# A change to a kernel

A Trainium2 kernel in Tile. Each change is traced through the code before it is run; then its result is given, and at the end why.

## The inputs

From the reference program:

~~~python
D_MODEL = 1024
BATCH = 1
SEQ = 128
DEPTH = 2
DEC_BATCH = 1
DEC_SEQ = 256
PAST_LEN = 128
GRID_W = 64
CHUNK = 128
N_GROUPS_A = 4
D_A = D_MODEL
N_HEADS = 8
HEAD_DIM = D_MODEL // (2 * N_HEADS)
V_DIM = 2 * HEAD_DIM
ATTN_W = N_HEADS * V_DIM
D_FF = ((8 * D_MODEL // 3 + 127) // 128) * 128
IN_W = 2 * D_A + 3 * ATTN_W + 2 * D_MODEL
N_MOD = 9
ROPE_THETA = 10000.0
Q_BLOCK = 128
EPS = 1e-6
kernel_name = 'hybrid_dit_gmlp_diffattn_step'
_first_inputs = setup_inputs
_narrow_inputs = setup_inputs
~~~

The reference program's inputs, by name, type and shape:

~~~text
x_prompt: float32 [1, 128, 1024]
x_sample: float32 [1, 256, 1024]
cache_k: float32 [1, 2, 128, 8, 128]
cache_v: float32 [1, 2, 128, 8, 128]
c: float32 [1, 1024]
c_ctx: float32 [1024]
w_mod: float32 [2, 1024, 9216]
b_mod: float32 [2, 9216]
g_norm: float32 [2, 3, 1024]
ffn1_w13: float32 [2, 1024, 5632]
ffn1_w2: float32 [2, 2816, 1024]
w_in: float32 [2, 1024, 7168]
sgu_gain: float32 [2, 1024]
w_spatial: float32 [2, 4, 128, 128]
b_spatial: float32 [2, 4, 128]
lam: float32 [2, 4, 64]
subln_gain: float32 [2, 128]
w_branch_a: float32 [2, 1024, 1024]
w_branch_b: float32 [2, 1024, 1024]
w_out: float32 [2, 1024, 1024]
ffn2_w13: float32 [2, 1024, 5632]
ffn2_w2: float32 [2, 2816, 1024]
g_final: float32 [1024]
~~~

## The kernel

This version passes the check below. Parts that the changes do not touch are left out, as marked.

~~~python
import math
from contextlib import ExitStack
import concourse.bass as bass
import concourse.tile as tile
from concourse import mybir
from concourse.masks import make_identity
from concourse._compat import with_exitstack
F32 = mybir.dt.float32
F32R = mybir.dt.float32r
AF = mybir.ActivationFunctionType
ALU = mybir.AluOpType
AX = mybir.AxisListType
P = 128
# ... lines 14 to 20 stand in the diff
GRID_W = 64
EPS = 1e-6
SWAP16 = [(i + 16) % 32 for i in range(32)]
# ... lines 24 to 30 stand in the diff
    tc: tile.TileContext,
    a: dict,
):
    nc = tc.nc
    T, V, S, G = nc.tensor, nc.vector, nc.scalar, nc.gpsimd
    cp = ctx.enter_context(tc.tile_pool(name="cp", bufs=1))
    sp = ctx.enter_context(tc.tile_pool(name="sp", bufs=1))
    pp = ctx.enter_context(tc.tile_pool(name="pp", bufs=1, space=bass.MemoryType.PSUM))
    def ps_mm():
        return pp.tile([P, 512], F32, tag="mm", name="mm", bufs=4)
    def tmp(w=NT):
        return sp.tile([P, w], F32, tag="t", name="t", bufs=4)
    def tiny(w, tag="y"):
        return sp.tile([P, w], F32, tag=tag, name=tag, bufs=6)
    ident = cp.tile([P, P], F32, name="ident")
    ones = cp.tile([P, P], F32, name="ones")
    epst = cp.tile([P, 1], F32, name="epst")
    nhalf = cp.tile([P, 4], F32, name="nhalf")
    cos_t = cp.tile([P, 256], F32, name="cos_t")
    sin_t = cp.tile([P, 256], F32, name="sin_t")
    cond = cp.tile([P, KD, 2], F32, name="cond")
    scond = cp.tile([P, KD, 32], F32, name="scond")
    bmod = cp.tile([P, DEPTH, 9, KD], F32, name="bmod")
    gnorm = cp.tile([P, DEPTH, 3, KD], F32, name="gnorm")
    sgain = cp.tile([P, DEPTH, KD], F32, name="sgain")
    sublng = cp.tile([P, DEPTH], F32, name="sublng")
    gfin = cp.tile([P, KD], F32, name="gfin")
    neglam = cp.tile([P, DEPTH], F32, name="neglam")
    modT = cp.tile([P, DEPTH, 9, KD, 2], F32, name="modT")
    amod = cp.tile([P, 3, KD, 2], F32, name="amod")
    x = cp.tile([P, KD, NT], F32, name="x")
    h_hi = cp.tile([P, KD, NT], F32R, name="h_hi")
    h_lo = cp.tile([P, KD, NT], F32R, name="h_lo")
    def slot(i, shape, dt=F32):
        return sp.tile(shape, dt, tag=f"S{i}", name=f"S{i}")
# ... lines 66 to 68 left out
    class Job:
        def __init__(self, keys, gen, mods=(), pre=None):
            self.first = len(chunks)
            chunks.extend(keys)
            self.n = len(keys)
            self.gen = gen
            self.mods = mods
            jobs.append(self)
    raw_of = {}
# ... lines 78 to 83 stand in the diff
        def see(key):
            if key not in seen:
                seen.add(key)
                order.append(key)
        for j in jobs:
            for m in j.mods:
                see(m)
            if j.n:
                lim = min(len(chunks), j.first + max(j.n, 1) + W_BUFS - 1)
                if j.n > W_BUFS:
                    lim = min(len(chunks), j.first + W_BUFS)
                while upto < lim:
                    see(chunks[upto][:-1])
                    upto += 1
                while upto < min(len(chunks), j.first + j.n + W_BUFS - 1):
                    see(chunks[upto][:-1])
                    upto += 1
    def dram_of(key):
        ap = a[key[0]]
        for i in key[1:]:
            ap = ap[i]
        return ap
    def load_next():
        while st["loaded"] < len(order) and st["loaded"] < st["done"] + RAW_BUFS:
            key = order[st["loaded"]]
            t = sp.tile([P, 2048], F32, tag="raw", name="raw", bufs=RAW_BUFS)
            nc.sync.dma_start(out=t, in_=dram_of(key))
            raw_of[key] = t
# ... lines 112 to 118 stand in the diff
        while st["split"] <= c:
            i = st["split"]
            key = chunks[i]
            half = key[-1]
            raw = raw_of[key[:-1]][:, half * 1024:(half + 1) * 1024]
            hi = sp.tile([P, 1024], F32R, tag="whi", name="whi", bufs=W_BUFS)
            lo = sp.tile([P, 1024], F32R, tag="wlo", name="wlo", bufs=W_BUFS)
            S.activation(out=hi, in_=raw, func=AF.Copy)
            V.tensor_tensor(out=lo, in0=raw, in1=hi.bitcast(F32), op=ALU.subtract)
            split_of[i] = (hi, lo)
            st["split"] += 1
            if half == 1:
                pair_done(key[:-1])
    def w_get(c):
        split_upto(c + W_BUFS - 1)
        return split_of.pop(c)
    bg = []
    def run_bg(n=1):
        for _ in range(n):
            if bg:
                bg.pop(0)()
    def step():
        while True:
# ... lines 142 to 154 left out
    def fill(n):
        for _ in range(n):
            if not step():
                return
    def run_until(job_index):
        while st["job"] < job_index or (st["job"] == job_index and st["cur"] is not None):
            if not step():
                return
    def mm3(ps, w_hi, w_lo, r_hi, r_lo, first, last):
        T.matmul(ps, lhsT=w_hi, rhs=r_hi, start=first, stop=False)
        T.matmul(ps, lhsT=w_lo, rhs=r_hi, start=False, stop=False)
        T.matmul(ps, lhsT=w_hi, rhs=r_lo, start=False, stop=last)
    def col_job(key, rhs, evac):
        def gen(c):
            hi, lo = w_get(c)
            ps = ps_mm()
            r_hi, r_lo = rhs()
            for kt in range(KD):
                sl = slice(kt * P, (kt + 1) * P)
                mm3(ps[:, :NT], hi[:, sl], lo[:, sl], r_hi[:, kt, :], r_lo[:, kt, :], kt == 0, kt == KD - 1)
                yield
            evac(ps[:, :NT])
        Job([key], gen)
    def group_job(keys, rhs, evacs, make):
        def gen(c):
# ... lines 180 to 184 left out
            for kt in range(KD):
# ... lines 186 to 189 left out
                sl = slice(kt * P, (kt + 1) * P)
# ... lines 191 to 196 left out
    def tokmajor_job(keys, lhs, evac, mods=None):
        state = {}
        def mk(i):
            def gen(c):
# ... lines 201 to 204 left out
                for k2 in range(2):
                    kt = 2 * i + k2
                    sl = slice(k2 * 512, (k2 + 1) * 512)
                    for j in range(3):
                        ts_ = slice(j * P, (j + 1) * P)
                        ps = state["ps"][j]
                        first, last = kt == 0, kt == KD - 1
                        T.matmul(ps, lhsT=l_hi[:, kt, ts_], rhs=hi[:, sl], start=first, stop=False)
                        T.matmul(ps, lhsT=l_hi[:, kt, ts_], rhs=lo[:, sl], start=False, stop=False)
                        T.matmul(ps, lhsT=l_lo[:, kt, ts_], rhs=hi[:, sl], start=False, stop=last)
                        if j == 0:
                            yield
                        elif j == 1:
                            yield
                        else:
                            yield
                            yield
# ... lines 222 to 224 left out
            return gen
        for i in range(4):
            Job([keys[i]], mk(i))
            if mods:
                mods.put()
    def split_act(dst_hi, dst_lo, src):
        S.activation(out=dst_hi, in_=src, func=AF.Copy)
# ... lines 232 to 238 stand in the diff
            key = ("w_mod", l, pc, j)
            raw = raw_of[key]
            for k2 in range(2):
                kt = 2 * j + k2
                for c in range(4):
                    T.matmul(
                        ps[32 * c:32 * c + 32, :],
                        lhsT=scond[:, kt, :],
                        rhs=raw[:, k2 * 1024 + c * 256:k2 * 1024 + (c + 1) * 256],
                        start=kt == 0, stop=kt == KD - 1,
                        tile_position=(0, 32 * c),
                    )
            pair_done(key)
            yield
        m = tmp(256)
        S.activation(out=m, in_=ps, func=AF.Copy)
        yield
        tp = big[:, 1, :256].rearrange("p (f c n) -> p f c n", f=2, c=4)
        for f in range(2):
            T.transpose(out=big[:, 1, f * P:(f + 1) * P], in_=m[:, f * P:(f + 1) * P], identity=ident)
        dst = modT[:, l, pc].rearrange("p (c f) n -> p c f n", f=2)
        b = bmod[:, l, pc].rearrange("p (c f) -> p c f", f=2)
        for f in range(2):
# ... lines 262 to 288 stand in the diff
            for _ in range(n):
                if not self.todo:
                    return
                go, ks = self.take()
                def gen(c, go=go):
                    go()
                    return iter(())
                Job([], gen, mods=ks)
        def rest(self):
            self.put(len(self.todo))
# ... lines 299 to 305 stand in the diff
        S.activation(out=sq, in_=x[:, dt, :], func=AF.Square)
        if dt < KD - 1:
            V.tensor_tensor(out=nst["acc"], in0=nst["acc"], in1=sq, op=ALU.add)
        else:
            nst["last"] = sq
    def rsqrt(v, w, E):
        r = tiny(w, "yr")
        e = tiny(w, "ye")
        G.tensor_tensor(out=r, in0=v, in1=nhalf[:, 0:w], op=ALU.pow)
        E.tensor_tensor(out=e, in0=v, in1=r, op=ALU.mult)
        if E is G:
            G.tensor_tensor(out=e, in0=e, in1=r, op=ALU.mult)
            G.tensor_scalar(out=e, in0=e, scalar1=-0.5, scalar2=1.5, op0=ALU.mult, op1=ALU.add)
            G.tensor_tensor(out=r, in0=e, in1=r, op=ALU.mult)
        else:
            E.scalar_tensor_tensor(out=e, in0=e, scalar=-0.5, in1=r, op0=ALU.mult, op1=ALU.mult)
            E.scalar_tensor_tensor(out=r, in0=e, scalar=1.5, in1=r, op0=ALU.add, op1=ALU.mult)
        return r
    def norm_stats0():
        nst["st"] = pp.tile([P, 2, 3, 2], F32, tag="ms", name="ms")
        for j in range(3):
            sl = slice(j * P, (j + 1) * P)
# ... lines 328 to 331 left out
    def norm_stats():
        stt = nst["st"]
        for j in range(3):
            sl = slice(j * P, (j + 1) * P)
# ... lines 336 to 340 left out
    def norm_bcast():
        r = nst["r"]
        rb = pp.tile([P, NT], F32, tag="ms", name="ms")
        dg = tmp()
        for j in range(3):
            sl = slice(j * P, (j + 1) * P)
# ... lines 347 to 395 left out
        Job([], gen, mods=[k for _, ks in steps for k in ks])
# ... lines 397 to 402 left out
    def ffn(l, i, w13, w2, mods, first=3):
        g_hi, g_lo = {}, {}
        pc_sh, pc_gt = 3 * i, 3 * i + 2
        def g_tile(f):
            b = f // 8
            if b not in g_hi:
                g_hi[b] = slot(2 * b, [P, 8, NT], F32R)
                g_lo[b] = slot(2 * b + 1, [P, 8, NT], F32R)
            return g_hi[b][:, f % 8, :], g_lo[b][:, f % 8, :]
        s_of = {}
        def gate_evac(f):
            def e(ps):
                s = tmp()
                S.activation(out=s, in_=ps, func=AF.Silu)
                s_of[f] = s
            return e
        def up_evac(f):
            def e(ps):
                s = s_of.pop(f)
                hi, lo = g_tile(f)
                V.tensor_tensor(out=s, in0=s, in1=ps, op=ALU.mult)
                split_act(hi, lo, s)
            return e
        keys, evs = [], []
        for f in range(NFF):
            keys += [(w13, l, f, 0), (w13, l, f, 1)]
            evs += [gate_evac(f), up_evac(f)]
# ... lines 430 to 438 stand in the diff
                hi, lo = w_get(c)
                for t in range(8):
                    dt, kt = divmod(ci * 8 + t, NFF)
                    if kt == 0:
                        pst["ps"] = ps_mm()
                    ps = pst["ps"]
                    sl = slice(t * P, (t + 1) * P)
                    a_hi, a_lo = g_tile(kt)
                    mm3(ps[:, :NT], hi[:, sl], lo[:, sl], a_hi, a_lo, kt == 0, kt == NFF - 1)
                    yield
                    if kt == NFF - 1:
                        update_x(l, pc_gt, dt, ps[:, :NT])
# ... lines 451 to 456 stand in the diff
        def u_evac(f):
            def e(ps):
                if "u" not in m:
                    m["u"] = slot(0, [P, KD, NT])
                S.activation(out=m["u"][:, f, :], in_=ps, func=AF.Gelu_apprx_tanh)
            return e
        def zv_evac(hf):
            def e(j, ps):
                if "zv" not in m:
                    m["zv"] = slot(1, [P, 3, D])
                    m["ssq"] = tiny(6, "ys")
                z = m["zv"][:, j, hf * 512:(hf + 1) * 512]
                S.activation(out=z, in_=ps, func=AF.Gelu_apprx_tanh)
                S.activation(out=ps, in_=z, func=AF.Square, accum_out=m["ssq"][:, 2 * j + hf:2 * j + hf + 1])
            return e
        def sgu_prep():
            m["ws"] = sp.tile([P, 4, P], F32, tag="e", name="ws", bufs=2)
# ... lines 474 to 486 stand in the diff
            V.tensor_tensor(out=v, in0=q[:, :, 0], in1=q[:, :, 1], op=ALU.add)
            V.tensor_scalar(out=v, in0=v, scalar1=1.0 / D, scalar2=EPS, op0=ALU.mult, op1=ALU.add)
            m["r"] = rsqrt(v, 3, G)
        def sgu_scale(j):
            V.tensor_scalar(
                out=m["zv"][:, j, :], in0=m["zv"][:, j, :], scalar1=m["r"][:, j:j + 1],
                scalar2=None, op0=ALU.mult)
        def sgu_block(cb):
            def f():
                if "a" not in m:
                    m["a"] = (slot(2, [P, KD, NT], F32R), slot(3, [P, KD, NT], F32R))
                ps = pp.tile([P, 3, P], F32, tag="tp", name="tp")
                g = cb // 2
                for j in range(3):
                    T.matmul(
                        ps[:, j, :], lhsT=m["zv"][:, j, cb * P:(cb + 1) * P], rhs=m["ws"][:, g, :],
                        start=True, stop=True)
                t = tmp()
                V.scalar_tensor_tensor(
                    out=t.rearrange("p (j q) -> p j q", j=3), in0=ps, scalar=sgain[:, l, cb:cb + 1],
                    in1=m["bb"][:, g:g + 1, :].to_broadcast([P, 3, P]), op0=ALU.mult, op1=ALU.add)
                V.tensor_tensor(out=t, in0=t, in1=m["u"][:, cb, :], op=ALU.mult)
                split_act(m["a"][0][:, cb, :], m["a"][1][:, cb, :], t)
            return f
# ... lines 511 to 531 stand in the diff
                    m["v"] = slot(1, [P, 3, D])
                sl = slice(hf * 512, (hf + 1) * 512)
                if j == 1:
# ... lines 535 to 565 stand in the diff
            return e
        def wk(pair, half):
            return ("w_in", l, pair, half)
        prep = lambda: sgu_prep()
        Job([], lambda c: iter_once(prep))
        group_job([wk(0, 0), wk(0, 1), wk(1, 0)], rhs_h, [u_evac(f) for f in range(3)], make_h(l, 1, SH2))
        def push_sgu():
            bg.append(sgu_norm)
            bg.append(lambda: (sgu_scale(0), sgu_scale(1)))
            bg.append(lambda: (sgu_scale(2), sgu_block(0)()))
            for cb in range(1, KD):
                bg.append(sgu_block(cb))
        col_job(wk(1, 1), rhs_h, u_evac(3))
        tokmajor_job([wk(4, 0), wk(4, 1), wk(5, 0), wk(5, 1)], rhs_h, zv_evac(0), mods)
        tokmajor_job([wk(6, 0), wk(6, 1), wk(7, 0), wk(7, 1)], rhs_h, zv_evac(1), mods)
        Job([], lambda c: iter_once(push_sgu))
# ... lines 582 to 590 stand in the diff
        mods.rest()
        att_start = len(jobs)
        side = []
        for f in range(0, KD, 2):
            side.append(("ga", f))
            side.append(("ba", f))
        PER = 27
# ... lines 598 to 606 stand in the diff
                kind, f = side.pop(0)
                for d in range(2):
                    if kind == "ga":
                        col_job(wk(20 + f // 2, d), rhs_h, gate_evac(0, f + d))
                    else:
                        col_job(("w_branch_a", l, f // 2, d), a_rhs, a_evac(f + d))
            pos += 16
        att_end = len(jobs)
        def rhs_b():
            return m["b"]
        def rhs_m():
            return m["mg"]
        for f in range(0, KD, 2):
            for d in range(2):
                col_job(wk(24 + f // 2, d), rhs_h, gate_evac(1, f + d))
            for d in range(2):
                col_job(("w_branch_b", l, f // 2, d), rhs_b, b_evac(f + d))
        for f in range(KD):
            col_job(("w_out", l, f // 2, f % 2), rhs_m, lambda ps, f=f: update_x(l, GT2, f, ps))
        units = [(h, j) for h in range(NH) for j in range(3)]
# ... lines 627 to 643 stand in the diff
            e = sp.tile([P, 2, NT], F32, tag="e", name="e", bufs=2)
            z = tiny(2, "yz")
            for i in range(2):
                S.activation(
                    out=e[:, i, 0:nk], in_=sc[:, i, 0:nk], func=AF.Exp, scale=0.125,
                    bias=mx[:, i:i + 1], accum_out=z[:, i:i + 1])
            us[n] = dict(e=e, z=z, nk=nk)
        def phase_c(n):
            u = us[n]
            e, z, nk = u["e"], u["z"], u["nk"]
            c = tiny(1, "yc")
            V.reciprocal(out=c, in_=z[:, 1:2])
            V.scalar_tensor_tensor(
                out=c, in0=z[:, 0:1], scalar=neglam[:, l:l + 1], in1=c, op0=ALU.mult, op1=ALU.mult)
            V.scalar_tensor_tensor(
                out=e[:, 0, 0:nk], in0=e[:, 1, 0:nk], scalar=c, in1=e[:, 0, 0:nk], op0=ALU.mult, op1=ALU.add)
        def phase_t(n):
            u = us[n]
            nk = u["nk"]
            tp = pp.tile([P, NT], F32, tag="tp", name="tp")
            for b in range(nk // P):
                sl = slice(b * P, (b + 1) * P)
                T.transpose(out=tp[:, sl], in_=u["e"][:, 0, sl], identity=ident)
            at = sp.tile([P, NT], F32, tag="at", name="at", bufs=1)
            S.activation(out=at[:, 0:nk], in_=tp[:, 0:nk], func=AF.Copy)
            u["at"] = at
        def phase_p(n):
            h, j = units[n]
# ... lines 672 to 681 stand in the diff
            junk = tmp(P)
            ms = tiny(1, "yo")
            S.activation(out=junk, in_=o, func=AF.Square, scale=1.0 / math.sqrt(P), accum_out=ms)
            z2 = tiny(1, "y2")
            G.tensor_tensor(out=z2, in0=u["z"][:, 0:1], in1=u["z"][:, 0:1], op=ALU.mult)
            G.tensor_scalar(out=z2, in0=z2, scalar1=EPS, scalar2=None, op0=ALU.mult)
            G.tensor_tensor(out=z2, in0=z2, in1=ms, op=ALU.add)
            u["r"] = rsqrt(z2, 1, G)
            u["o"] = o
        def phase_o(n):
            u = us[n]
            ob = tmp(P)
            S.activation(out=ob, in_=u["o"], func=AF.Copy, scale=u["r"])
            u["ob"] = ob
        def phase_x(n):
            h, j = units[n]
            u = us.pop(n)
            if "b" not in m:
                m["b"] = (slot(4, [P, KD, NT], F32R), slot(5, [P, KD, NT], F32R))
            tp = pp.tile([P, P], F32, tag="ms", name="ms")
            T.transpose(out=tp, in_=u["ob"], identity=ident)
            js = slice(j * P, (j + 1) * P)
            hi, lo = m["b"][0][:, h, js], m["b"][1][:, h, js]
            S.activation(out=hi, in_=tp, func=AF.Copy, scale=sublng[:, l:l + 1])
            V.scalar_tensor_tensor(
                out=lo, in0=tp, scalar=sublng[:, l:l + 1], in1=hi.bitcast(F32), op0=ALU.mult, op1=ALU.subtract)
        def attention():
# ... lines 709 to 726 stand in the diff
                if n >= 2:
                    phase_x(n - 2)
                if 1 <= n <= nu:
                    phase_p(n - 1)
                fill(2)
            run_until(att_end)
        return att_start, attention
# ... lines 734 to 748 stand in the diff
            make_h(0, 0, SH1)(0)
            yield
# ... lines 751 to 767 stand in the diff
    norm_job(make_h(1, 2, SH3), mods)
    ffn(1, 2, "ffn2_w13", "ffn2_w2", mods)
    plan_order()
    order.insert(7, order.pop(8))
    with tc.manual_schedule():
        make_identity(nc, ident)
        V.memset(ones, 1.0)
        V.memset(nhalf, -0.5)
        V.memset(scond, 0.0)
        nc.scalar.dma_start(out=cond, in_=a["cond"])
        load_next()
# ... lines 779 to 803 stand in the diff
        while step():
            pass
        norm_stats0()
        norm_stats()
        norm_bcast()
        y = slot(0, [P, KD, NT])
        for dt in range(KD):
            V.scalar_tensor_tensor(
                out=y[:, dt, :], in0=x[:, dt, :], scalar=gfin[:, dt:dt + 1], in1=nst["rb"],
                op0=ALU.mult, op1=ALU.mult)
            nc.sync.dma_start(out=a["y"][:, dt, :], in_=y[:, dt, :])
def _cols(w, n0, n):
    L = w.shape[0]
    t = w[:, :, n0:n0 + n].reshape(L, 8, 128, n // 256, 2, 128)
    return t.transpose(0, 3, 2, 4, 1, 5).reshape(L, n // 256, 128, 2048)
def _rows(w, n0):
    L = w.shape[0]
    t = w[:, :, n0:n0 + 1024].reshape(L, 2, 4, 128, 2, 512)
    return t.transpose(0, 4, 1, 3, 2, 5).reshape(L, 4, 128, 2048)
def kernel(**inputs):
    import numpy as np
    import concourse.bacc as _bacc
    import concourse.tile as _tile
    from concourse import mybir as _mybir
    from concourse.bass_utils import run_bass_kernel_spmd as _run
    i = {k: np.asarray(v) for k, v in inputs.items()}
# ... lines 830 to 836 stand in the diff
    arr["b_mod"] = i["b_mod"].reshape(L, 9, 8, 128).transpose(3, 0, 1, 2)
    arr["g_norm"] = i["g_norm"].reshape(L, 3, 8, 128).transpose(3, 0, 1, 2)
    for n in ("ffn1", "ffn2"):
        w = i[n + "_w13"].reshape(L, 8, 128, 2, 22, 128)
        arr[n + "_w13"] = w.transpose(0, 4, 2, 3, 1, 5).reshape(L, 22, 128, 2048)
        w = i[n + "_w2"].reshape(L, 22, 128, 8, 128).transpose(0, 3, 1, 2, 4).reshape(L, 11, 16, 128, 128)
        arr[n + "_w2"] = w.transpose(0, 1, 3, 2, 4).reshape(L, 11, 128, 2048)
    w = i["w_in"]
    qk = w[:, :, 2048:4096].reshape(L, 8, 128, 2, 8, 128).transpose(0, 4, 2, 3, 1, 5).reshape(L, 8, 128, 2048)
    arr["w_in"] = np.concatenate(
        [_cols(w, 0, 1024), _rows(w, 1024), qk, _rows(w, 4096), _cols(w, 5120, 1024), _cols(w, 6144, 1024)], axis=1)
    for n in ("w_branch_a", "w_branch_b", "w_out"):
        arr[n] = _cols(i[n], 0, 1024)
    arr["sgu_gain"] = i["sgu_gain"].reshape(L, 8, 128).transpose(2, 0, 1)
    arr["w_spatial"] = i["w_spatial"].transpose(0, 3, 1, 2)
    arr["b_spatial"] = i["b_spatial"].reshape(L, 4, 128)
    arr["lam"] = i["lam"].reshape(L * 4 * 64)
    arr["subln_gain"] = i["subln_gain"].T
    arr["g_final"] = i["g_final"].reshape(8, 128).T
    arr["cache_k"] = i["cache_k"][0].transpose(0, 2, 3, 1)
    arr["cache_v"] = i["cache_v"][0].transpose(0, 2, 1, 3)
    n = np.arange(256)
    row, col = (n // GRID_W).astype(np.float32), (n % GRID_W).astype(np.float32)
    fr = np.float32(10000.0) ** (-np.arange(0, 32, 2, dtype=np.float32) / np.float32(32))
    p = np.arange(128)
    ang = np.where(((p % 64) < 32)[:, None], row[None, :], col[None, :]) * fr[p % 16][:, None]
    arr["cos"] = np.cos(ang).astype(np.float32)
    arr["sin"] = (np.where((p % 32) < 16, -1.0, 1.0)[:, None] * np.sin(ang)).astype(np.float32)
    outs = {"y": (128, 8, 384), "new_k": (L, 8, 128, 128), "new_v": (L, 128, 1024)}
    nc = _bacc.Bacc("TRN2", target_bir_lowering=False, num_devices=1)
    arrays, aps = {}, {}
    for k, v in arr.items():
        arrays[f"in_{k}"] = c(v)
        aps[k] = nc.dram_tensor(f"in_{k}", v.shape, _mybir.dt.float32, kind="ExternalInput").ap()
    for k, s in outs.items():
        aps[k] = nc.dram_tensor(f"out_{k}", s, _mybir.dt.float32, kind="ExternalOutput").ap()
    with _tile.TileContext(nc) as tc:
        hybrid_step(tc, aps)
    r = _run(nc, [arrays], core_ids=[0])
    o = {k: r.results[0][f"out_{k}"] for k in outs}
# ... lines 877 to 880 stand in the diff
~~~

## The check

Each version is built for the chip and then run in the instruction-level simulator with its race detector on. The run must end, and the outputs must be finite and agree with the reference within bounds. A version can fail by a data race, a semaphore race, a deadlock, NaN or inf, wrong values, a read of memory that it has not written, or a refusal by the build. The simulator fills memory that was never written with NaN and refuses most reads of bytes that still belong to an earlier tile. Tile gives a tile its slot at its first write; tiles of one tag take their slots in the order in which the code first writes them, while other ready work may be reordered; a deadlock over slots is found when the kernel is built. The race detector takes semaphore waits and drains, with what follows from them, as order. Queue order serves between TensorE's matmuls and transposes, except in the row-tile case below; on another engine it does not order a compute instruction's write after an earlier compute instruction's read, whatever the distance. It also counts as data races, when nothing orders them, two engines on one PSUM bank and 32-partition quadrant, reads included; two matmuls from different row tiles of one tiling mode into one bank and quadrant; and two Pool instructions in which different Q7 cores both read or both write the same 16 partitions, the cores being counted from each operand's start partition. A wait on an engine's compute instruction covers its earlier compute instructions. Most reads of SBUF or PSUM bytes last written under another tensor's name are refused, padding included.

## Change 1, to the kernel above

~~~diff
--- before.py
+++ after.py
@@ -14,7 +14,6 @@
 D = 1024
 KD = 8
 NT = 384
-NCTX = 128
 DEPTH = 2
 NFF = 22
 NH = 8
@@ -24,7 +23,9 @@
 RAW_BUFS = 4
 W_BUFS = 4
 SH1, SC1, GT1, SH2, SC2, GT2, SH3, SC3, GT3 = range(9)
-TOK = ((0, 0, 128), (1, 128, 384))
+TOK = ((1, 0, 256), (0, 256, 384))
+CTXS = slice(256, 384)
+LATS = slice(0, 256)
 @with_exitstack
 def hybrid_step(
     ctx: ExitStack,
@@ -78,6 +79,7 @@
     split_of = {}
     st = {"loaded": 0, "done": 0, "split": 0, "job": 0, "cur": None}
     order = []
+    gone = set()
     def plan_order():
         seen = set()
         upto = 0
@@ -112,7 +114,9 @@
             st["loaded"] += 1
     def pair_done(key):
         del raw_of[key]
-        st["done"] += 1
+        gone.add(key)
+        while st["done"] < st["loaded"] and order[st["done"]] in gone:
+            st["done"] += 1
         load_next()
     def split_upto(c):
         c = min(c, len(chunks) - 1)
@@ -232,7 +236,15 @@
         V.tensor_tensor(out=dst_lo, in0=src, in1=dst_hi.bitcast(F32), op=ALU.subtract)
     def mod_keys(l, pc):
         return [("w_mod", l, pc, j) for j in range(4)]
-    def mod_piece(l, pc, wide=False):
+    def mod_finish(l, pc):
+        if pc in (SC1, SC2, SC3):
+            i = pc // 3
+            V.scalar_tensor_tensor(
+                out=amod[:, i], in0=modT[:, l, pc], scalar=1.0,
+                in1=gnorm[:, l, i, :].unsqueeze(2).to_broadcast([P, KD, 2]), op0=ALU.add, op1=ALU.mult)
+        elif pc in (GT1, GT2, GT3):
+            V.tensor_scalar(out=modT[:, l, pc], in0=modT[:, l, pc], scalar1=0.5, scalar2=None, op0=ALU.mult)
+    def mod_piece(l, pc):
         big = pp.tile([P, 2, 512], F32, tag="sc", name="sc")
         ps = big[:, 0, :256]
         for j in range(4):
@@ -262,27 +274,66 @@
             V.tensor_tensor(
                 out=dst[:, :, f, :], in0=tp[:, f, :, 0:2],
                 in1=b[:, :, f:f + 1].to_broadcast([P, 4, 2]), op=ALU.add)
-        if pc in (SC1, SC2, SC3):
-            i = pc // 3
-            V.scalar_tensor_tensor(
-                out=amod[:, i], in0=modT[:, l, pc], scalar=1.0,
-                in1=gnorm[:, l, i, :].unsqueeze(2).to_broadcast([P, KD, 2]), op0=ALU.add, op1=ALU.mult)
-        elif pc in (GT1, GT2, GT3):
-            V.tensor_scalar(out=modT[:, l, pc], in0=modT[:, l, pc], scalar1=0.5, scalar2=None, op0=ALU.mult)
+        mod_finish(l, pc)
+        yield
+    def mod_piece_v(l, pc):
+        acc0 = sp.tile([P, 1024], F32, tag="KA", name="acc0")
+        acc1 = [sp.tile([P, 512], F32, tag=t, name="acc1") for t in ("KL", "kf")]
+        parts = [(0, slice(0, 1024), acc0), (1, slice(0, 512), acc1[0]), (1, slice(512, 1024), acc1[1])]
+        for j in range(4):
+            key = ("w_mod", l, pc, j)
+            raw = raw_of[key]
+            for k2 in range(2):
+                kt = 2 * j + k2
+                for n, cols, acc in parts:
+                    src = raw[:, k2 * 1024 + cols.start:k2 * 1024 + cols.stop]
+                    s = scond[:, kt, n:n + 1]
+                    if kt == 0:
+                        V.tensor_scalar(out=acc, in0=src, scalar1=s, scalar2=None, op0=ALU.mult)
+                    else:
+                        V.scalar_tensor_tensor(
+                            out=acc, in0=src, scalar=s, in1=acc, op0=ALU.mult, op1=ALU.add)
+                if k2 == 1:
+                    pair_done(key)
+                yield
+        big = pp.tile([P, 2, 512], F32, tag="sc", name="sc")
+        srcs = [acc0[:, 0:512], acc0[:, 512:1024], acc1[0], acc1[1]]
+        for g in range(4):
+            T.matmul(
+                big[32 * g:32 * g + 32, 0, :], lhsT=ones[:, 0:32], rhs=srcs[g], start=True, stop=True,
+                tile_position=(0, 32 * g))
+        ms = [tmp(256), tmp(256)]
+        for f in range(2):
+            S.activation(out=ms[f], in_=big[:, 0, f * 256:(f + 1) * 256], func=AF.Copy)
+        yield
+        for b in range(4):
+            T.transpose(
+                out=big[:, 1, b * P:(b + 1) * P], in_=ms[b // 2][:, (b % 2) * P:(b % 2 + 1) * P], identity=ident)
+        tp = big[:, 1, :].rearrange("p (b n f x) -> p n f b x", b=4, n=2, f=2)
+        dst = modT[:, l, pc].rearrange("p (f b) n -> p f b n", f=2)
+        bm = bmod[:, l, pc].rearrange("p (f b) -> p f b", f=2)
+        for n in range(2):
+            V.tensor_tensor(out=dst[:, :, :, n], in0=tp[:, n, :, :, 0], in1=bm, op=ALU.add)
+        mod_finish(l, pc)
         yield
     class Mods:
-        def __init__(self, pieces):
+        def __init__(self, pieces=(), pieces_v=()):
             self.todo = []
             for l, pc in pieces:
-                it = [None]
+                it = [None, mod_piece]
                 ks = mod_keys(l, pc)
                 for n in range(6):
                     self.todo.append((it, l, pc, ks[n:n + 1]))
+            for l, pc in pieces_v:
+                it = [None, mod_piece_v]
+                ks = mod_keys(l, pc)
+                for n in range(10):
+                    self.todo.append((it, l, pc, ks[n // 2:n // 2 + 1] if n % 2 == 0 else []))
         def take(self):
             it, l, pc, ks = self.todo.pop(0)
             def go():
                 if it[0] is None:
-                    it[0] = mod_piece(l, pc)
+                    it[0] = it[1](l, pc)
                 next(it[0])
             return go, ks
         def put(self, n=1):
@@ -299,7 +350,7 @@
     nst = {}
     def norm_sq(dt):
         if dt == 0:
-            nst["acc"] = sp.tile([P, NT], F32, tag="acc", name="acc")
+            nst["acc"] = sp.tile([P, NT], F32, tag="at", name="acc")
             S.activation(out=nst["acc"], in_=x[:, dt, :], func=AF.Square)
             return
         sq = tmp()
@@ -430,9 +481,10 @@
         group_job(keys[:first], rhs_h, evs[:first], make_h(l, i, pc_sh))
         for c in range(first, 2 * NFF):
             col_job(keys[c], rhs_h, evs[c])
+            if c == first and l == 0 and i == 0:
+                Job([], lambda c: iter_once(small_loads))
             if c % 2 == 0:
                 mods.put()
-        mods.rest()
         pst = {}
         def mk(ci):
             def gen(c):
@@ -451,6 +503,8 @@
             return gen
         for ci in range(NFF):
             Job([(w2, l, ci // 2, ci % 2)], mk(ci))
+            mods.put()
+        assert not mods.todo
     def mixer(l, mods):
         lam_init = 0.8 - 0.6 * math.exp(-0.3 * l)
         m = {}
@@ -474,13 +528,6 @@
             nc.sync.dma_start(out=m["ws"], in_=a["w_spatial"][l])
             m["bb"] = sp.tile([P, 4, P], F32, tag="e", name="bb", bufs=2)
             nc.sync.dma_start(out=m["bb"], in_=a["b_spatial"][l].partition_broadcast(P))
-            load_cache(0)
-        kc, vc = {}, {}
-        def load_cache(h):
-            kc[h] = sp.tile([P, P], F32, tag="kc", name="kc", bufs=2)
-            nc.sync.dma_start(out=kc[h], in_=a["cache_k"][l, h])
-            vc[h] = sp.tile([P, P], F32, tag="vc", name="vc", bufs=2)
-            nc.sync.dma_start(out=vc[h], in_=a["cache_v"][l, h])
         def sgu_norm():
             q = m["ssq"].rearrange("p (j f) -> p j f", f=2)
             v = tiny(3, "yv")
@@ -511,21 +558,46 @@
         def flush_bg():
             while bg:
                 run_bg(1)
-        qk = {}
-        def qk_evac(h, which):
+        qf, kf, qa, ka, kl, vc = {}, {}, {}, {}, {}, {}
+        def rope(lat):
+            sw = tmp(256)
+            V.stream_shuffle(out=sw, in_=lat, mask=SWAP16)
+            V.tensor_tensor(out=sw, in0=sw, in1=sin_t, op=ALU.mult)
+            V.tensor_tensor(out=lat, in0=lat, in1=cos_t, op=ALU.mult)
+            V.tensor_tensor(out=lat, in0=lat, in1=sw, op=ALU.add)
+        def q_evac(h):
             def e(ps):
-                t = sp.tile([P, NT], F32, tag="qk"[which], name="qk"[which], bufs=2)
-                S.activation(out=t, in_=ps, func=AF.Copy)
-                if which:
-                    nc.sync.dma_start(out=a["new_k"][l, h], in_=t[:, 0:NCTX])
-                lat = t[:, NCTX:NT]
-                sw = tmp(256)
-                V.stream_shuffle(out=sw, in_=lat, mask=SWAP16)
-                V.tensor_tensor(out=sw, in0=sw, in1=sin_t, op=ALU.mult)
-                V.tensor_tensor(out=lat, in0=lat, in1=cos_t, op=ALU.mult)
-                V.tensor_tensor(out=lat, in0=lat, in1=sw, op=ALU.add)
-                qk[h, which] = t
+                qf[h] = sp.tile([P, NT], F32, tag="qf", name="qf")
+                S.activation(out=qf[h], in_=ps, func=AF.Copy)
+                rope(qf[h][:, LATS])
             return e
+        def k_evac(h):
+            def e(ps):
+                t = sp.tile([P, 512], F32, tag="kf", name="kf")
+                nc.sync.dma_start(out=t[:, 0:P], in_=a["cache_k"][l, h])
+                S.activation(out=t[:, P:512], in_=ps, func=AF.Copy)
+                nc.sync.dma_start(out=a["new_k"][l, h], in_=t[:, 384:512])
+                rope(t[:, P:384])
+                kf[h] = t
+                if h == 0:
+                    build(0)
+            return e
+        def build(h):
+            q, k = qf.pop(h), kf.pop(h)
+            qa[h] = sp.tile([P, 2, NT], F32R, tag="QA", name="QA")
+            ka[h] = sp.tile([P, 2, 512], F32R, tag="KA", name="KA")
+            kl[h] = sp.tile([P, 512], F32R, tag="KL", name="KL")
+            lower, upper = slice(0, 64), slice(64, 128)
+            for i, own, oth in ((0, lower, upper), (1, upper, lower)):
+                S.activation(out=qa[h][own, i, :], in_=q[own, :], func=AF.Copy)
+                V.tensor_copy(out=ka[h][own, i, :], in_=k[own, :])
+                S.activation(out=ka[h][oth, i, :], in_=k[own, :], func=AF.Copy)
+                V.tensor_tensor(
+                    out=qa[h][oth, i, :], in0=q[own, :], in1=qa[h][own, i, :].bitcast(F32), op=ALU.subtract)
+                V.tensor_tensor(
+                    out=kl[h][own, :], in0=k[own, :], in1=ka[h][own, i, :].bitcast(F32), op=ALU.subtract)
+            vc[h] = sp.tile([P, P], F32, tag="vc", name="vc", bufs=2)
+            nc.sync.dma_start(out=vc[h], in_=a["cache_v"][l, h])
         def v_evac(hf):
             def e(j, ps):
                 if "v" not in m:
@@ -535,31 +607,35 @@
                     V.tensor_copy(out=m["v"][:, j, sl], in_=ps)
                 else:
                     S.activation(out=m["v"][:, j, sl], in_=ps, func=AF.Copy)
-                if j == 0:
-                    nc.sync.dma_start(out=a["new_v"][l][:, sl], in_=m["v"][:, 0, sl])
+                if j == 2:
+                    nc.sync.dma_start(out=a["new_v"][l][:, sl], in_=m["v"][:, 2, sl])
             return e
         tg = {}
         def gate_evac(which, f):
             def e(ps):
-                t = sp.tile([P, NT], F32, tag="tg", name="tg", bufs=2)
+                if which == 0:
+                    if "ma" not in m:
+                        m["ma"] = slot(0, [P, KD, NT])
+                    t = m["ma"][:, f, :]
+                else:
+                    if f % 2 == 0:
+                        tg["t"] = sp.tile([P, 2, NT], F32, tag="QA", name="tg")
+                    t = tg["t"][:, f % 2, :]
                 S.activation(out=t, in_=ps, func=AF.Tanh, scale=0.5)
-                tg[which, f] = t
             return e
         def a_rhs():
             flush_bg()
             return m["a"]
         def a_evac(f):
             def e(ps):
-                if "ma" not in m:
-                    m["ma"] = slot(0, [P, KD, NT])
                 V.scalar_tensor_tensor(
-                    out=m["ma"][:, f, :], in0=tg.pop((0, f)), scalar=1.0, in1=ps, op0=ALU.add, op1=ALU.mult)
+                    out=m["ma"][:, f, :], in0=m["ma"][:, f, :], scalar=1.0, in1=ps, op0=ALU.add, op1=ALU.mult)
             return e
         def b_evac(f):
             def e(ps):
                 if "mg" not in m:
                     m["mg"] = (slot(2, [P, KD, NT], F32R), slot(3, [P, KD, NT], F32R))
-                t = tg.pop((1, f))
+                t = tg["t"][:, f % 2, :]
                 V.scalar_tensor_tensor(out=t, in0=t, scalar=1.0, in1=ps, op0=ALU.add, op1=ALU.mult)
                 V.tensor_tensor(out=t, in0=t, in1=m["ma"][:, f, :], op=ALU.add)
                 split_act(m["mg"][0][:, f, :], m["mg"][1][:, f, :], t)
@@ -582,9 +658,9 @@
         for f in range(4, 8):
             col_job(wk(f // 2, f % 2), rhs_h, u_evac(f))
             mods.put()
-        col_job(wk(8, 0), rhs_h, qk_evac(0, 0))
+        col_job(wk(8, 0), rhs_h, q_evac(0))
         mods.put()
-        col_job(wk(8, 1), rhs_h, qk_evac(0, 1))
+        col_job(wk(8, 1), rhs_h, k_evac(0))
         vk = [wk(16 + i // 2, i % 2) for i in range(8)]
         tokmajor_job(vk[:4], rhs_h, lambda j, ps: (flush_bg() if j == 0 else None, v_evac(0)(j, ps)))
         tokmajor_job(vk[4:], rhs_h, v_evac(1))
@@ -598,9 +674,9 @@
         pos, hq = 0, 1
         qk_job = {}
         while side or hq < NH:
-            if hq < NH and (not side or pos + 32 > PER * hq - 10):
-                col_job(wk(8 + hq, 0), rhs_h, qk_evac(hq, 0))
-                col_job(wk(8 + hq, 1), rhs_h, qk_evac(hq, 1))
+            if hq < NH and (not side or pos + 32 > PER * hq - 14):
+                col_job(wk(8 + hq, 0), rhs_h, q_evac(hq))
+                col_job(wk(8 + hq, 1), rhs_h, k_evac(hq))
                 qk_job[hq] = len(jobs)
                 hq += 1
             else:
@@ -627,17 +703,14 @@
         us = {}
         def phase_s(n):
             h, j = units[n]
-            q, k = qk[h, 0], qk[h, 1]
-            nk = P if j == 0 else NT
+            keys = slice(0, 384) if j < 2 else slice(384, 512)
+            nk = keys.stop - keys.start
             sc = pp.tile([P, 2, 512], F32, tag="sc", name="sc")
+            js = slice(j * P, (j + 1) * P)
             for i in range(2):
                 rows = slice(i * 64, (i + 1) * 64)
-                lq = q[rows, j * P:(j + 1) * P]
-                if j == 0:
-                    T.matmul(sc[:, i, 0:P], lhsT=lq, rhs=k[rows, 0:P], start=True, stop=True)
-                else:
-                    T.matmul(sc[:, i, 0:P], lhsT=lq, rhs=kc[h][rows, :], start=True, stop=True)
-                    T.matmul(sc[:, i, P:NT], lhsT=lq, rhs=k[rows, P:NT], start=True, stop=True)
+                T.matmul(sc[:, i, 0:nk], lhsT=qa[h][:, i, js], rhs=ka[h][:, i, keys], start=True, stop=False)
+                T.matmul(sc[:, i, 0:nk], lhsT=qa[h][rows, i, js], rhs=kl[h][rows, keys], start=False, stop=True)
             mx = tiny(2, "ym")
             V.tensor_reduce(out=mx, in_=sc[:, :, 0:nk], op=ALU.max, axis=AX.X)
             V.tensor_scalar(out=mx, in0=mx, scalar1=-0.125, scalar2=None, op0=ALU.mult)
@@ -672,10 +745,10 @@
             u = us[n]
             at = u["at"]
             hs = slice(h * P, (h + 1) * P)
-            if j == 0:
-                vs = [m["v"][:, 0, hs]]
+            if j == 2:
+                vs = [m["v"][:, 2, hs]]
             else:
-                vs = [vc[h], m["v"][:, 1, hs], m["v"][:, 2, hs]]
+                vs = [vc[h], m["v"][:, 0, hs], m["v"][:, 1, hs]]
             o = ps_mm()[:, 0:P]
             for b, vv in enumerate(vs):
                 T.matmul(o, lhsT=at[:, b * P:(b + 1) * P], rhs=vv, start=b == 0, stop=b == len(vs) - 1)
@@ -709,18 +782,16 @@
             nu = len(units)
             for n in range(nu + 2):
                 if n < nu:
-                    h, j = units[n]
-                    if j == 0 and h in qk_job:
-                        run_until(qk_job[h])
-                    if j == 2 and h + 1 < NH:
-                        load_cache(h + 1)
                     phase_s(n)
+                if 1 <= n <= nu:
+                    phase_t(n - 1)
                 if n >= 2:
                     phase_o(n - 2)
-                fill(2)
-                if 1 <= n <= nu:
-                    phase_t(n - 1)
-                fill(2)
+                if n < nu and units[n][1] == 2 and units[n][0] + 1 < NH:
+                    h = units[n][0] + 1
+                    run_until(qk_job[h])
+                    build(h)
+                fill(4)
                 if n < nu:
                     phase_c(n)
                 fill(3)
@@ -734,15 +805,33 @@
     def iter_once(f):
         f()
         return iter(())
+    def small_loads():
+        for t, n in ((sgain, "sgu_gain"), (sublng, "subln_gain"), (gfin, "g_final"), (cos_t, "cos"), (sin_t, "sin")):
+            nc.sync.dma_start(out=t, in_=a[n])
+        lamb = sp.tile([P, DEPTH, 4, 64], F32, tag="e", name="lamb", bufs=2)
+        nc.sync.dma_start(out=lamb.rearrange("p l r d -> p (l r d)"), in_=a["lam"].partition_broadcast(P))
+        lp = tmp(256).rearrange("p (l r d) -> p l r d", l=2, r=2)
+        lv = lamb.rearrange("p l (r two) d -> p l r two d", two=2)
+        V.tensor_tensor(out=lp, in0=lv[:, :, :, 0, :], in1=lv[:, :, :, 1, :], op=ALU.mult)
+        le = tiny(4, "yl")
+        le3 = le.rearrange("p (l r) -> p l r", l=2)
+        V.tensor_reduce(out=le3, in_=lp, op=ALU.add, axis=AX.X)
+        S.activation(out=le, in_=le, func=AF.Exp)
+        V.tensor_tensor(out=neglam, in0=le3[:, :, 1], in1=le3[:, :, 0], op=ALU.subtract)
+        for l in range(DEPTH):
+            lam_init = 0.8 - 0.6 * math.exp(-0.3 * l)
+            V.tensor_scalar(out=neglam[:, l:l + 1], in0=neglam[:, l:l + 1], scalar1=-lam_init, scalar2=None, op0=ALU.add)
+            V.tensor_scalar(out=sublng[:, l:l + 1], in0=sublng[:, l:l + 1], scalar1=1.0 - lam_init, scalar2=None, op0=ALU.mult)
     def start_job():
         def gen(c):
             n = 0
             for pc in (SC1, SH1):
                 for _ in mod_piece(0, pc):
                     n += 1
-                    if n == 8:
+                    if n == 6:
                         norm_stats0()
                         norm_stats()
+                    if n == 8:
                         norm_bcast()
                     if n == 9:
                         split_upto(1)
@@ -751,17 +840,17 @@
         Job([], gen, mods=mod_keys(0, SC1) + mod_keys(0, SH1))
     start_job()
     marks = []
-    ffn(0, 0, "ffn1_w13", "ffn1_w2", Mods([(0, GT1), (0, SC2), (0, SH2)]), first=2)
-    mods = Mods([(0, GT2), (0, SC3), (0, SH3)])
+    ffn(0, 0, "ffn1_w13", "ffn1_w2", Mods((), [(0, p) for p in (GT1, SC2, SH2, SC3)]), first=2)
+    mods = Mods([(0, GT2), (0, SH3)])
     norm_job(make_h(0, 1, SH2), mods)
     marks.append(mixer(0, mods))
-    mods = Mods([(0, GT3), (1, SC1), (1, SH1)])
+    mods = Mods([(0, GT3)], [(1, SC1), (1, SH1)])
     norm_job(make_h(0, 2, SH3), mods)
     ffn(0, 2, "ffn2_w13", "ffn2_w2", mods)
-    mods = Mods([(1, GT1), (1, SC2), (1, SH2)])
+    mods = Mods([(1, GT1)], [(1, p) for p in (SC2, SH2, SC3)])
     norm_job(make_h(1, 0, SH1), mods)
     ffn(1, 0, "ffn1_w13", "ffn1_w2", mods)
-    mods = Mods([(1, GT2), (1, SC3), (1, SH3)])
+    mods = Mods([(1, GT2), (1, SH3)])
     norm_job(make_h(1, 1, SH2), mods)
     marks.append(mixer(1, mods))
     mods = Mods([(1, GT3)])
@@ -779,25 +868,10 @@
         for kt in range(0, KD, 4):
             nc.sync.dma_start(out=x[:, kt:kt + 4, :], in_=a["x"][:, kt:kt + 4, :])
         S.activation(out=scond[:, :, 0:2], in_=cond, func=AF.Silu)
-        for t, n in ((bmod, "b_mod"), (gnorm, "g_norm"), (sgain, "sgu_gain"), (sublng, "subln_gain"),
-                     (gfin, "g_final"), (cos_t, "cos"), (sin_t, "sin")):
+        for t, n in ((bmod, "b_mod"), (gnorm, "g_norm")):
             nc.scalar.dma_start(out=t, in_=a[n])
-        lamb = sp.tile([P, DEPTH, 4, 64], F32, tag="e", name="lamb", bufs=2)
-        nc.scalar.dma_start(out=lamb.rearrange("p l r d -> p (l r d)"), in_=a["lam"].partition_broadcast(P))
         for dt in range(KD):
             norm_sq(dt)
-        lp = tmp(256).rearrange("p (l r d) -> p l r d", l=2, r=2)
-        lv = lamb.rearrange("p l (r two) d -> p l r two d", two=2)
-        V.tensor_tensor(out=lp, in0=lv[:, :, :, 0, :], in1=lv[:, :, :, 1, :], op=ALU.mult)
-        le = tiny(4, "yl")
-        le3 = le.rearrange("p (l r) -> p l r", l=2)
-        V.tensor_reduce(out=le3, in_=lp, op=ALU.add, axis=AX.X)
-        S.activation(out=le, in_=le, func=AF.Exp)
-        V.tensor_tensor(out=neglam, in0=le3[:, :, 1], in1=le3[:, :, 0], op=ALU.subtract)
-        for l in range(DEPTH):
-            lam_init = 0.8 - 0.6 * math.exp(-0.3 * l)
-            V.tensor_scalar(out=neglam[:, l:l + 1], in0=neglam[:, l:l + 1], scalar1=-lam_init, scalar2=None, op0=ALU.add)
-            V.tensor_scalar(out=sublng[:, l:l + 1], in0=sublng[:, l:l + 1], scalar1=1.0 - lam_init, scalar2=None, op0=ALU.mult)
         for start, att in marks:
             run_until(start)
             att()
@@ -830,7 +904,7 @@
     c = np.ascontiguousarray
     L = DEPTH
     arr = {}
-    xa = np.concatenate([i["x_prompt"][0], i["x_sample"][0]], axis=0)
+    xa = np.concatenate([i["x_sample"][0], i["x_prompt"][0]], axis=0)
     arr["x"] = xa.T.reshape(8, 128, 384).transpose(1, 0, 2)
     arr["cond"] = np.stack([i["c_ctx"], i["c"][0]], axis=1).reshape(8, 128, 2).transpose(1, 0, 2)
     arr["w_mod"] = i["w_mod"].reshape(L, 4, 2, 128, 9, 1024).transpose(0, 4, 1, 3, 2, 5).reshape(L, 9, 4, 128, 2048)
@@ -877,4 +951,4 @@
     y = o["y"].transpose(2, 1, 0).reshape(384, 1024)
     new_k = o["new_k"].transpose(0, 3, 1, 2)[None]
     new_v = o["new_v"].reshape(1, L, 128, 8, 128)
-    return c(y[:128])[None], c(y[128:])[None], c(new_k), c(new_v)
+    return c(y[256:])[None], c(y[:256])[None], c(new_k), c(new_v)
~~~

### Trace

1. The hunks in order.
- Constants: `NCTX` goes. `TOK`, `CTXS` and `LATS` put the latent tokens at 0:256 and the context at 256:384.
- `pair_done`: `done` becomes the length of the finished prefix of `order`.
- `mod_finish` is factored out. `mod_piece_v` is new: tags `KA`, `KL`, `kf`, `t`, and PSUM `sc`.
- `Mods`: `pieces_v`, ten entries each.
- `norm_sq`: `acc` moves to tag `at`.
- `ffn`: `small_loads` job, puts in the w2 loop, an assert.
- `mixer`: cache tiles `kc` go; `qf`, `kf`, `QA`, `KA`, `KL` have one buffer each, `vc` two; `build` is new.
- `v_evac`, the gates and `b_evac` use new indices and the `QA` tag.
- Side-job placement: constant 10 becomes 14.
- `phase_s`: two accumulating matmuls per half. `phase_p`: new V order.
- `attention`: `build` in each j==2 unit but the last, fills regrouped. Startup timing, Mods lists, host packing and unpacking change.

2. Do the v pieces fit their entries? `mod_piece_v` yields 4*2 = 8 times, once after the copies and once at the end: 10, against `range(10)`. `ks[n // 2:n // 2 + 1]` gives keys 0..3 at n=0,2,4,6 and an empty slice at n=8. In ffn(0,0), c=2,4,...,42 gives 21 puts and the w2 loop 22: 43 against 40 entries. ffn(0,2) has at most 6+20=26 and ffn(1,0) at most 6+30=36, against 20+22=42. The assert holds. GT1 finishes at the tenth put, before the first `update_x`.

3. Can the prefix rule starve a raw read? A v key stays held from its n=2j put to the next. Between them at most two chunks run, adding at most one pair, and `RAW_BUFS` is 4, so three later keys fit behind the held one. In startup, `order.insert(7, order.pop(8))` places the first weight pair at 7. At n==9, keys 0..6 are done, `split_upto(1)` finishes 7, and key 8 is already loaded. No starvation.

4. Layout of `mod_piece_v`. Four ones-matmuls write quadrants 32g with `tile_position=(0, 32 * g)`, all in row tile 0. Row groups are n0 low, n0 high, n1 low, n1 high; `tp` reads "(b n f x)" and `dst` is "(f b)", so column f*512+b*128 lands in kt 4f+b. All 128 rows of `ms` are written. The transposes use the second bank of `sc`. This closes.

5. Scores. For i=0, `qa` lower is q_hi and upper q_lo; `ka` has k_hi in both halves; `kl` lower is k minus k_hi. The first matmul gives q_hi·k_hi + q_lo·k_hi, the second q_hi·k_lo. For i=1 the halves swap, and `rows` is the own half. Each i has its own bank, so the two 64-row tiles never share one. In each `tensor_tensor` of `build` both inputs start in `own`, so no mixed input quadrants arise. Keys 0:384 are cache plus latents and 384:512 the context, matching `vs` in `phase_p` and the host order.

6. Who holds `qf`? `q_evac(h)` writes it by `S.activation(out=qf[h], in_=ps, func=AF.Copy)` in a tag without `bufs`, from a pool with `bufs=1`. The readers of `qf[h]` end in `build(h)`. So `q_evac(h+1)` must come after `build(h)` in the written order. Nothing in `q_evac` forces that; beyond h=0 only step counts do.

7. Placement of the q/k jobs. Each entry adds `pos += 16`, for two `col_job`s of 8 yields each. The condition is pos+32 > 27*hq-14.
- hq=1: 32 > 13 at pos 0. hq=2: 48 > 40 at 16. At 32, 64 > 67 fails: side. hq=3: 80 > 67 at 48. hq=4: 96 > 94 at 64.
- At 80, 112 > 121 fails: side. hq=5: 128 > 121 at 96. At 112, 144 > 148 fails: side. hq=6: 160 > 148 at 128. hq=7: 176 > 175 at 144.
- The remaining five side entries follow, to 240.

8. Placement of the builds. Each iteration fills 4+3+2 = 9 steps. `build(h)` stands in iteration n=3h-1 before its fill, after 9*(3h-1) = 27h-9 steps: 18, 45, 72, 99, 126, 153, 180 for h=1..7. All k jobs needed then are finished (hq=6 ends at 144), so `run_until` adds nothing.

9. When is the q evacuation? `col_job` yields after kt=7 and calls `evac` on the next resumption. A job at position p makes its eighth yield in step p+8, and `evac` runs in step p+9 if a finished generator costs no step of its own. The body of `step` is partly left out; its `while True` and the count of 16 for two jobs fit that reading.
- q2: step 25, `build(1)` after 18. Safe.
- q3: step 57, after 45. Safe.
- q4: step 73, `build(3)` after 72. Safe by one step, if attention starts exactly at position 0.
- q5: step 105, after 99. Safe.
- q6: step 137, after 126. Safe.
- q7: step 153, and `build(6)` stands after 153 steps. Here `q_evac(7)` comes first.

10. Does the start offset rescue q7? `run_until(start)` stops between steps; the step that ends the preceding job may also run the first step of the new one. That moves the jobs earlier against the builds, so q7 stays too early and q4 at 73 would collide with `build(3)` as well. Only a `step` that charges for a finished job would move q7 later, and the printed lines do not show one.

11. Consequence at q7. `qf[6]` still waits for `build(6)`. The first write of the new `qf` tile needs the only slot, whose release needs the reads `S.activation(out=qa[h][own, i, :], in_=q[own, :], ...)` and the V reads. These are issued later. The code runs inside `tc.manual_schedule()`, so the ScalarE copy into `qf[7]` stands ahead of ScalarE's own reads of `qf[6]`. The Trainium skill's PSUM page says ScalarE's queue is strict FIFO. The write waits for an instruction behind it: a cycle over slots.

12. The remaining shared tags. `kf`: `k_evac(7)` is at step 161, after `build(6)`. `QA`, `KA` and `KL` are rewritten in `build(h+1)` after `phase_s` of unit j==2, the last reader. `tg` in `QA` starts past `att_end`: 26*9=234 steps do not pass 240. `acc` in `at` comes with norms outside attention. The v pieces run only in ffn phases, when no q/k tile is alive. `small_loads` comes before all its readers in the mixer. These close.

13. The arithmetic and layouts hold. The one fault met is the single `qf` buffer: head 7's q evacuation reaches the queue just before `build(6)`. It rests on step counting with part of `step` unseen, yet both likely start offsets give it. The forecast is a slot deadlock found when the kernel is built.

Verdict before the run: it deadlocks (chance of passing: 33 in 100).

### Result

The version deadlocked.

~~~text
DeadlockException: Deadlock detected!
Tile qf_4344 (needed by I-4345, InstActivation from kernel.py::571) is waiting for a slot of tag 'qf' (without tag= or offset=, a tile's tag is its name) of pool 'sp' (bufs=1); all of that tag's slots are held by qf_4198.
Tile kf_4441 (needed by I-4442, InstDMACopy from kernel.py::577) is waiting for a slot of tag 'kf' (without tag= or offset=, a tile's tag is its name) of pool 'sp' (bufs=1); all of that tag's slots are held by kf_4278.
If the tiles on a line above must be live at the same time, raise bufs= for their tag or give some of them another tag.
  line 947, in kernel: with _tile.TileContext(nc) as tc:
~~~

## Trying a fix

Steps 6 to 11 found this. `qf_4344` waits on ScalarE for `qf_4198`; `kf_4441`'s DMA waits for `kf_4278`, which the same late `build` should free. Likely head 7 or, by step 10's offset, 4. The constant 14 advances both; 12 delays both.

~~~diff
--- before.py
+++ after.py
@@ -675,5 +675,5 @@
         qk_job = {}
         while side or hq < NH:
-            if hq < NH and (not side or pos + 32 > PER * hq - 14):
+            if hq < NH and (not side or pos + 32 > PER * hq - 12):
                 col_job(wk(8 + hq, 0), rhs_h, q_evac(hq))
                 col_job(wk(8 + hq, 1), rhs_h, k_evac(hq))
~~~

The q/k pairs now start at 0, 16, 48, 80, 96, 128 and 160. Evacuations of q2 to q7 fall at 25, 57, 89, 105, 137 and 169, after builds at 18, 45, 72, 99, 126 and 153; one step earlier is still safe. Each k job ends before its build, the tightest by one step. No space is added. The left-out `step` and faults hidden behind the deadlock remain risks. Chance of passing: 83 in 100.

The patched version passed the check.

The run confirms that delaying the q/k pairs of heads 4 and 7, the only two that move, removes the deadlock. It does not show which head met it; naming heads 7 and 4 leaned on the left-out `step`. The patched version was not run on a chip. The patch cures the fault and keeps the single buffers. It gives up the earlier start of heads 4 and 7: a side entry now precedes each, and the order of the jobs is the one that the constant 10 before the change gives. `bufs=2` for `qf` is another place to try, at the price of space; it was not run.

## Why change 1 failed

With one buffer, the first write of a new tile waits for the last reads of the old one, so it must not stand on its engine's queue ahead of such a read or of work that the read needs. Here the q evacuation and reads in `build` are both on ScalarE, so the evacuation must follow the previous head's `build`. The rule comes from the stated slot behaviour and the message. Before the change, the line `tag="qk"[which], name="qk"[which], bufs=2` gave q and k two slots each.

With 14 the condition admits a start at 27*hq-45, so by step 9's count an evacuation in step 27*hq-36, the last step before `build(hq-1)`. With 12 the earliest start is 27*hq-43, which leaves two steps.

On a chip. The build stops while the instructions are being ordered, so no program exists and nothing reaches a chip.

The trace in hindsight. The forecast was right. Steps 6 to 9 decided it, and steps 6 to 8 hold when recounted.

Step 9 rested on left-out lines of `step`, that a finished job costs no step. Step 10 rested on a guess at the start offset. The result settles that a `qf` collision exists, but not whether head 7 or head 4 met it first. Step 12's "run only in ffn phases" also rested on left-out lines, since `norm_job` receives the same `mods`. The patched version leaves those parts unchanged and passes.

To carry over. When a change takes buffers from a tag, or moves its first writes or last reads against each other, count at which step each new first write and each last read of the tile whose slot it needs are issued, for every trip. Where the written order is fixed, as inside `tc.manual_schedule()`, a first write queued ahead of such a read on the same engine, or ahead of work that the read needs, is a slot cycle.
